# A change to a kernel

A Trainium2 kernel in raw Bass. Each change is traced through the code before it is run; then its result is given, and at the end why.

## The inputs

From the reference program:

~~~python
D_MODEL = 1024
BATCH = 1
SEQ = 512
DEPTH = 1
DEC_BATCH = 1
DEC_SEQ = 32
PAST_LEN = 256
CHUNK = 64
POOL_WIDTH = 512
POOL_GROUPS = 4
POOL_GROUP_DIM = POOL_WIDTH // POOL_GROUPS
POOL_WINDOWS = (2, 4, 8, 16)
POOL_STATE = max(POOL_WINDOWS) - 1
SB_HEADS = 8
SB_HEAD_DIM = 64
SB_WIDTH = SB_HEADS * SB_HEAD_DIM
Q_BLOCK = 128
D_FF = 4 * D_MODEL
PLE_DIM = 256
IN_WIDTH = POOL_WIDTH + 3 * SB_WIDTH + 2 * D_MODEL
EPS = 1e-6
kernel_name = "stickbreak_pool_hybrid_step"
_drawn_inputs = setup_inputs
def setup_inputs(seed: int = 0) -> dict:
    key = jax.random.key(seed)
    ks = jax.random.split(key, 24)
    f32 = jnp.float32
    def nrm(k, shape, scale):
        return jax.random.normal(k, shape, f32) * scale
    return {
        "x_prompt": nrm(ks[0], (BATCH, SEQ, D_MODEL), 1.0),
        "x_sample": nrm(ks[1], (DEC_BATCH, DEC_SEQ, D_MODEL), 1.0),
        "cache_k": nrm(ks[2], (DEPTH, DEC_BATCH, PAST_LEN, SB_HEADS, SB_HEAD_DIM), 1.0),
        "cache_v": nrm(ks[3], (DEPTH, DEC_BATCH, PAST_LEN, SB_HEADS, SB_HEAD_DIM), 1.0),
        "state_pool": nrm(ks[4], (DEPTH, DEC_BATCH, POOL_STATE, POOL_WIDTH), 1.0),
        "p_prompt": nrm(ks[5], (DEPTH, BATCH, SEQ, PLE_DIM), 1.0),
        "p_sample": nrm(ks[6], (DEPTH, DEC_BATCH, DEC_SEQ, PLE_DIM), 1.0),
        "g_mix": 1.0 + nrm(ks[7], (DEPTH, D_MODEL), 0.05),
        "w_in": nrm(ks[8], (DEPTH, D_MODEL, IN_WIDTH), D_MODEL ** -0.5),
        "b_gate": nrm(ks[9], (DEPTH, 2 * D_MODEL), 0.1),
        "w_pool_grp": nrm(ks[10], (DEPTH, POOL_GROUPS, POOL_GROUP_DIM, POOL_GROUP_DIM), POOL_GROUP_DIM ** -0.5),
        "pool_scale": 1.0 + nrm(ks[11], (DEPTH, POOL_WIDTH), 0.1),
        "w_pool_up": nrm(ks[12], (DEPTH, POOL_WIDTH, D_MODEL), POOL_WIDTH ** -0.5),
        "w_sb_up": nrm(ks[13], (DEPTH, SB_WIDTH, D_MODEL), SB_WIDTH ** -0.5),
        "w_out": nrm(ks[14], (DEPTH, D_MODEL, D_MODEL), D_MODEL ** -0.5),
        "g_mlp": 1.0 + nrm(ks[15], (DEPTH, D_MODEL), 0.05),
        "w_up": nrm(ks[16], (DEPTH, D_MODEL, D_FF), D_MODEL ** -0.5),
        "w_down": nrm(ks[17], (DEPTH, D_FF, D_MODEL), D_FF ** -0.5),
        "g_ple": 1.0 + nrm(ks[18], (DEPTH, D_MODEL), 0.05),
        "w_ple_gate": nrm(ks[19], (DEPTH, D_MODEL, D_MODEL), D_MODEL ** -0.5),
        "w_ple_proj": nrm(ks[20], (DEPTH, PLE_DIM, D_MODEL), PLE_DIM ** -0.5),
        "g_final": 1.0 + nrm(ks[21], (D_MODEL,), 0.05),
    }
def setup_inputs(seed=0):
    import zlib
    import numpy as np
    out = dict(_drawn_inputs(seed))
    spreads = {}
    factors = {'b_gate': 2.691, 'g_ple': 23.213}
    for name, (base, spread) in spreads.items():
        noise = np.random.default_rng([zlib.crc32(name.encode()), seed]).standard_normal(out[name].shape)
        drawn = base * np.exp(spread * noise) if base else spread * noise
        out[name] = __import__('jax').numpy.asarray(drawn.astype(out[name].dtype))
    for name, factor in factors.items():
        out[name] = (out[name] * factor).astype(out[name].dtype)
    return out
~~~

## The kernel

This version passes the check below. Parts that the changes do not touch are left out, as marked.

~~~python
from contextlib import ExitStack
import numpy as np
import concourse.bass as bass
from concourse import mybir
ALU = mybir.AluOpType
ACT = mybir.ActivationFunctionType
F32 = mybir.dt.float32
F32R = mybir.dt.float32r
P = 128
D_MODEL = 1024
SEQ = 512
DEC = 32
PAST = 256
TOK = SEQ + DEC
HALF = TOK // 2
HEADS = 8
DH = 64
PAIRS = HEADS * DH // P
# ... lines 19 to 21 left out
D_FF = 4 * D_MODEL
PLE = 256
EPS = 1e-6
KT = D_MODEL // P
QB = SEQ // P
S1_PER = 8
POOL_SQUARES = KT // 2
T_MIX = PAIRS * S1_PER
T_OUT = T_MIX + KT
T_MLP = T_OUT + KT
CHUNKS = D_FF // D_MODEL
T_UP = 7
T_CHUNK = 2 * T_UP + KT
T_PLE = T_MLP + CHUNKS * T_CHUNK
N_TILES = T_PLE + 2 * (T_UP + 1)
W_RING = 4
RAW_RING = 2
AHEAD = W_RING - 1
N_GRP = T_MIX
N_VS = N_GRP + GROUPS + KT // 2
N_POOL = [N_GRP + GROUPS + m + (m >= KT // 2) for m in range(KT)]
# ... lines 43 to 63 stand in the diff
        group("up", 2 * c + 1, 1)
        seq.extend((("down", c, q), q % 4, False) for q in range(KT))
    group("ple", 0, 0, "stat2")
# ... lines 67 to 73 left out
def t_down(c, q):
    return T_MLP + c * T_CHUNK + 2 * T_UP + q
def t_ple(g, s):
# ... lines 77 to 92 stand in the diff
ZS = HEADS * DEC
PADW = STATE + SEQ + STATE + DEC
# ... lines 95 to 97 left out
LOG_EXP = "natural_log_exp_and_others"
# ... lines 99 to 124 left out
STAGED = stage_results()
NTH = {name: N_OUT + i for i, (name, _, _) in enumerate(STAGED)}
# ... lines 127 to 129 left out
def taken_count(n):
    return N_OUT + sum(not by_act for _, _, by_act in STAGED[:n - N_OUT + 1])
def copied_count(n):
    return sum(by_act for _, _, by_act in STAGED[:n - N_OUT + 1])
def hybrid_step_kernel(nc, w_tiles, x_t, p_t, ck_t, cv, state_t, w_grp, vecs,
                       y_t, k_t, v_t, pool_t):
    ctx = ExitStack()
    with ctx:
        def sb(name, shape, dt=F32):
            return ctx.enter_context(nc.sbuf_tensor(name, shape, dt))
        def sem(name):
            return ctx.enter_context(nc.semaphore(name))
        xt = sb("xt", [P, KT, TOK])
        rn = sb("rn", [P, TOK])
        ev = sb("ev", [P, 3, 576])
        work = sb("work", [P, Z_COLS])
        negone = sb("negone", [P, P], F32R)
        vec = sb("vec", [P, 4 * KT + 2 * KT + GROUPS])
        invc = sb("invc", [P, STATE + 1])
        w_hi = sb("w_hi", [P, W_RING, KT, P], F32R)
        w_lo = sb("w_lo", [P, W_RING, KT, P], F32R)
        b_hi = sb("b_hi", [P, KT * TOK], F32R)
        b_base = nc.sbuf_base - KT * TOK * 4
        b_lo = sb("b_lo", [P, KT * TOK], F32R)
        raw = sb("raw", [P, RAW_RING, D_MODEL])
# ... lines 155 to 159 left out
        def at(part, name, shape, dt=F32):
            t = nc.alloc_sbuf_tensor_at(name, shape, dt, offset=place[part])
            place[part] += 4 * int(np.prod(shape[1:]))
            return t
# ... lines 164 to 177 left out
        place = [base, base + MIXER]
        u_hi = at(0, "u_hi", [P, 7, KT // 2, HALF], F32R)
# ... lines 180 to 186 stand in the diff
        g_mix, g_mlp, g_ple, g_fin, bgate, pscale = (
            vec[:, 0:KT], vec[:, KT:2 * KT], vec[:, 2 * KT:3 * KT], vec[:, 3 * KT:4 * KT],
            vec[:, 4 * KT:6 * KT], vec[:, 6 * KT:6 * KT + GROUPS])
        def halves(ap):
            return ap.rearrange("p (a c) -> p a c", a=2)
        def cols(buf, k, lo=0, hi=TOK):
# ... lines 193 to 204 left out
        QOF, KOF, VOF, SOF, GOF = 0, TOK, 2 * TOK, 2 * TOK + SEQ, KT * TOK - GROUPS * P
# ... lines 206 to 214 left out
        acc = work[:, 0:TOK]
        var = work[:, TOK:2 * TOK]
        parts = h_of[:, :, :, :].rearrange("p f n t -> p (f n t)").rearrange("p (s c) -> p s c", c=HALF)
        P_NT1, P_B11, P_B12, P_B21, P_B22, P_NT2, P_T3, P_T4 = range(8)
        def raw_buf(n):
            b = n % RAW_BUFS
            return raw[:, b, :] if b < RAW_RING else raw_more[:, b - RAW_RING, :]
        def slot(n):
            return psum[:, 2 * slot_of(n):2 * slot_of(n) + 2, 0:HALF]
        def made(g, half, token_half):
            h = h_two if g == UP_GROUPS + 1 else h_of
            return h[:, half, :, token_half * HALF:(token_half + 1) * HALF]
# ... lines 227 to 229 left out
        rn_twice = rn[:, :].unsqueeze(1).broadcast_to([P, 2, TOK])
        taken = sem("taken")
# ... lines 232 to 236 left out
        half_in = [sem("half_in0"), sem("half_in1")]
        half_hi_done = sem("half_hi_done")
# ... lines 239 to 244 stand in the diff
        uhi_done = sem("uhi_done")
        ulo_done = sem("ulo_done")
        rel_done = sem("rel_done")
        whi_done = sem("whi_done")
        wlo_done = sem("wlo_done")
        full = sem("full")
# ... lines 251 to 255 left out
        sq_done = sem("sq_done")
        sq_added = sem("sq_added")
# ... lines 258 to 288 left out
        yblo_done = sem("yblo_done")
# ... lines 290 to 293 left out
        res_done = sem("res_done")
# ... lines 295 to 302 left out
        def raw_count(n):
            b = n % RAW_BUFS
            return 16 * (n // RAW_BUFS + 1 + (T_MLP // RAW_RING - 1 + b if b < RAW_RING else 0))
        def source(t):
# ... lines 307 to 327 stand in the diff
        def _(sp):
            first = (("w", 0), ("x", 0), ("x", 1), ("w", 1), ("x", 2), ("x", 3), ("x", 4), ("w", 2), ("x", 5),
                     ("x", 6), ("x", 7))
            for what, n in first:
                if what == "x":
                    sp.dma_start(xt[:, n, :], x_t[n, :, :]).then_inc(x_in[n], 16)
                elif n < 2:
                    part = slice(n * D_MODEL // 2, (n + 1) * D_MODEL // 2)
                    sp.dma_start(raw[:, 0, part], w_tiles[0, :, part]).then_inc(half_in[n], 16)
                else:
                    sp.dma_start(raw[:, 1, :], w_tiles[1, :, :]).then_inc(raw_in[1], 16)
            with sp.Fori(1, T_MLP // RAW_RING) as r:
# ... lines 340 to 385 stand in the diff
            sp.wait_ge(out_done, 16 * KT)
        @block.gpsimd
        def _(pool):
# ... lines 389 to 402 left out
            def link(ins):
                pool_own_count[0] += 1
                ins.then_inc(pool_own, 1)
                pool.wait_ge(pool_own, pool_own_count[0])
# ... lines 407 to 444 left out
            for g in range(HEADS):
                pool.wait_ge(sp_done, g + 1)
                mask_diagonals(spm_done)
                if g % 2 == 0:
                    sums = window_sums(g // 2)
# ... lines 450 to 453 left out
                if g % 2 == 0 and g != HEADS - 2:
                    window_mean(g // 2, sums)
            new = work_s2.rearrange("p (h q) -> p h q", h=HEADS)
            for ready, done in ((sp_done, spm_done), (prob_done, pm_done)):
# ... lines 458 to 486 stand in the diff
            def split(t, i=0, per=0, left=None):
                if left is None:
                    left = results_by(t - W_RING)
                s = t % W_RING
                act.wait_ge(raw_in[t % RAW_RING], 16 * (t // RAW_RING + t % RAW_RING) + i * (16 * per // RAW_RING))
                if left is not None:
                    act.wait_ge(full, left + i * per)
                act.activation(w_hi[:, s, :, :].rearrange("p k c -> p (k c)"), raw[:, t % RAW_RING, :],
                               ACT.Copy).then_inc(whi_done, 1)
            def hi(t):
                src, landed = source(t)
# ... lines 498 to 508 left out
            def square(k, n0, m=None):
                if k >= 2:
                    act.wait_ge(sq_added, n0 + k - 1)
                act.activation(ev[:, 1 + k % 2, 0:TOK], xt[:, k if m is None else m, :], ACT.Square)\
                   .then_inc(sq_done, 1)
# ... lines 514 to 517 left out
            def tables(name):
                act.preload_act_table_set(name)
# ... lines 520 to 655 left out
            for m in range(KT):
# ... lines 657 to 659 left out
                act.activation(cols(b_hi, m), gates[:, m, :], ACT.Copy).then_inc(bhi_done, 1)
# ... lines 661 to 680 stand in the diff
                ahead(T_OUT + q)
                act.wait_ge(taken, N_OUT + q + 1)
# ... lines 683 to 694 stand in the diff
            def up_group(g):
                for s in range(T_UP):
                    n = NTH[("up", g, s)]
                    ahead(t_up(g, s))
# ... lines 699 to 714 stand in the diff
                up_group(2 * c)
                up_group(2 * c + 1)
                for q in range(KT):
# ... lines 718 to 720 left out
                    if c == CHUNKS - 1:
                        if q == 0:
                            act.wait_ge(hlo_done, 2 * UP_GROUPS)
# ... lines 724 to 734 stand in the diff
                for s in range(T_UP):
# ... lines 736 to 764 stand in the diff
            for s in kv_out:
                act.wait_ge(s, 16 * PAIRS)
        @block.tensor
        def _(pe):
# ... lines 769 to 798 left out
            B = (b_hi, b_lo)
# ... lines 800 to 819 left out
            def sums(hh, i):
                g = 2 * i + hh
                pe.wait_ge(slo_done, g + 1)
                for b in range(QB):
                    for c in range(b, QB):
                        lhs = negtri if c == b else negone
                        z = z_ps[:, Z_OFF[b] + P * (c - b):Z_OFF[b] + Z_LEN[b]]
                        for part in (b_hi, b_lo):
                            mm = pe.matmul(z, lhs[:, :], part[:, SOF + Z_OFF[c]:SOF + Z_OFF[c] + Z_LEN[c]],
                                           start=False, stop=(c == QB - 1), skip_group_check=True)
                mm.then_inc(c_done, 1)
# ... lines 831 to 963 left out
            def place_for(n):
                for m in range(n - 1, -1, -1):
                    if slot_of(m) == slot_of(n):
                        return pe.wait_ge(*taken_of(m))
            for q in range(KT):
# ... lines 969 to 971 left out
                dense(slot(n), t % W_RING, ALL, B,
                      (lambda k: (blo_done, k + 1)) if q == 0 else None).then_inc(full, 1)
            def product_of(t, n, s, made_by=None):
# ... lines 975 to 985 stand in the diff
                                           stop=(k == KT // 2 - 1 and w_part is w_lo), skip_group_check=True)
                return mm
            def statistics(name, n_squares):
                place_for(NTH[(name,)])
                pe.wait_ge(sq_added, n_squares)
                out = slot(NTH[(name,)])
                for h in range(2):
                    mm = pe.matmul(out[:, h, :], negone[:, :].bitcast(F32), acc[:, h * HALF:(h + 1) * HALF],
                                   start=True, stop=True)
                mm.then_inc(full, 1)
# ... lines 996 to 1002 stand in the diff
                    for q in range(2):
                        t, n = t_down(c, q), NTH[("down", c, q)]
                        if nth == 1:
                            weights(t)
                            place_for(n)
                        if q == 0:
                            pe.wait_ge(hlo_done, 4 * c + nth)
                        mm = dense(slot(n), t % W_RING, [(k, k) for k in ks], B, opens=(nth == 1), closes=(nth == 4))
# ... lines 1011 to 1017 left out
            for c in range(CHUNKS):
                first = c == 0
# ... lines 1020 to 1022 left out
            def embedding(q):
# ... lines 1024 to 1030 left out
                for k in range(PLE // P):
                    wk = k * (KT // 2) + q % (KT // 2)
                    for h in range(2):
                        c = slice(k * TOK + h * HALF, k * TOK + (h + 1) * HALF)
                        mm = product(slot(n)[:, h, :], w_hi[:, t % W_RING, wk, :], w_lo[:, t % W_RING, wk, :],
                                     b_hi[:, c], b_lo[:, c], k == 0, k == PLE // P - 1)
# ... lines 1037 to 1046 stand in the diff
            def link(ins):
                own[0] += 1
                ins.then_inc(dve_own, 1)
                dve.wait_ge(dve_own, own[0])
            def split(t, i=0, per=0):
                s = t % W_RING
                dve.wait_ge(whi_done, t + 1 + i * per)
                dve.tensor_tensor(w_lo[:, s, :, :].rearrange("p k c -> p (k c)"), raw[:, t % RAW_RING, :],
                                  w_hi[:, s, :, :].rearrange("p k c -> p (k c)"), ALU.subtract).then_inc(wlo_done, 1)
            def ahead(t):
                t += AHEAD
                if t < N_TILES:
                    src = source(t)[0] if t >= T_MLP else raw[:, t % RAW_RING, :]
                    dve.wait_ge(whi_done, t + 1)
# ... lines 1061 to 1066 stand in the diff
                                         in1=cols(a_hi, k), op0=ALU.mult, op1=ALU.subtract).then_inc(xlo_done, 1)
            def add_square(k, n0):
                dve.wait_ge(sq_done, n0 - POOL_SQUARES + k + 1)
                e = ev[:, 1 + k % 2, 0:TOK]
                if k == 0:
                    dve.tensor_copy(acc, e).then_inc(sq_added, 1)
                else:
                    dve.wait_ge(sq_added, n0 + k)
                    dve.tensor_tensor(acc, acc, e, ALU.add).then_inc(sq_added, 1)
# ... lines 1076 to 1269 left out
            def add_residual(n, m):
                dve.wait_ge(full, n + 1)
# ... lines 1272 to 1321 stand in the diff
                dve.tensor_tensor(b_lo[:, k * TOK:(k + 2) * TOK], made_half(g, half),
                                  b_hi[:, k * TOK:(k + 2) * TOK], ALU.subtract).then_inc(hlo_done, 1)
            def statistics(name, nth):
                dve.wait_ge(full, NTH[(name,)] + 1)
                inverse_rms(slot(NTH[(name,)]), nth, taken)
# ... lines 1327 to 1342 stand in the diff
                up_group(2 * c)
# ... lines 1344 to 1350 stand in the diff
                    add_residual(NTH[("down", c, q)], ORDER[q])
                    if c == CHUNKS - 1:
# ... lines 1353 to 1381 stand in the diff
            statistics("stat3", 4)
            for m in range(KT):
                dve.scalar_tensor_tensor(out=xt[:, m, :], in0=xt[:, m, :], scalar=g_fin[:, m:m + 1],
                                         in1=rn[:, :], op0=ALU.mult, op1=ALU.mult).then_inc(fin_done, 1)
_SHAPES = [("y_t", (KT, P, TOK)), ("k_t", (PAIRS, P, TOK)), ("v_t", (PAIRS, P, TOK)),
           ("pool_t", (2, P, GROUPS, STATE))]
def kernel(x_prompt, x_sample, cache_k, cache_v, state_pool, p_prompt, p_sample,
# ... lines 1389 to 1397 left out
        return np.concatenate([prompt, sample], axis=0).T
# ... lines 1399 to 1401 left out
     pool_scale, w_pool_up, w_sb_up, w_out, g_mlp, w_up, w_down, g_ple, w_ple_gate, w_ple_proj, g_final) = (
        np.asarray(a) for a in (x_prompt, x_sample, cache_k, cache_v, state_pool, p_prompt, p_sample, g_mix,
                                w_in, b_gate, w_pool_grp, pool_scale, w_pool_up, w_sb_up, w_out, g_mlp, w_up,
                                w_down, g_ple, w_ple_gate, w_ple_proj, g_final))
# ... lines 1406 to 1414 left out
    ordered = [P * m for m in ORDER]
    tiles += column_tiles(w_out[0], ordered)
# ... lines 1417 to 1423 stand in the diff
        return out
    def group_starts(g):
        return [[P * (4 * half + 2 * g + two) for two in range(2)] for half in range(2)]
    for c in range(CHUNKS):
        part = w_up[0][:, D_MODEL * c:D_MODEL * (c + 1)]
        for g in range(2):
            tiles += group_tiles(part, group_starts(g))
# ... lines 1431 to 1437 stand in the diff
        "x_t": rows(features_first(x_prompt[0], x_sample[0]).reshape(KT, P, TOK)),
        "p_t": rows(features_first(p_prompt[0, 0], p_sample[0, 0]).reshape(PLE // P, P, TOK).transpose(1, 0, 2)),
# ... lines 1440 to 1447 left out
    ins = [nc.dram_tensor(n, a.shape, F32, kind="ExternalInput").ap() for n, a in arrays.items()]
# ... lines 1449 to 1458 left out
~~~

## The check

Each version is built for the chip and then run in the instruction-level simulator with its race detector on. The run must end, and the outputs must be finite and agree with the reference within bounds. A version can fail by a data race, a semaphore race, a deadlock, NaN or inf, wrong values, a read of memory that it has not written, or a refusal by the build. The simulator fills memory that was never written with NaN and refuses most reads of bytes that still belong to an earlier tile.

## Change 1, to the kernel above

~~~diff
--- before.py
+++ after.py
@@ -43,21 +43,25 @@
 N_ATT = N_GRP + GROUPS + KT + 1
 N_OUT = N_ATT + KT
 ORDER = (0, 4, 1, 5, 2, 6, 3, 7)
+PROJ_ORDER = (0, 1, 4, 5, 2, 3, 6, 7)
 SIDES = ("A11", "S1", "S2", "S4", "S3", "A12", "A22")
 NT1, B11, B21, B22, NT2, T3, T4 = range(7)
 OPERAND = (B11, NT1, NT2, B22, T3, B21, T4)
 IN_X = (True, False, True, False, True, False, True)
 OPENS = (True, True, False, False, False, True, False)
-BY_ACT = (True, True, True, False, False, False, True)
-LOADS = ("A11", "A21", "A22", "A12")
+BY_ACT = (True, True, True, False, False, False, False)
 UP_GROUPS = 2 * CHUNKS
-RAW_BUFS = 8
+LOADS = ("A11", "S1", "A12", "S3", "A22")
+ADDED = {"S1": ("A21", "A22"), "S3": ("A21", "A11")}
+MADE_IN = {"S2": "A11", "S4": "S1"}
+QUARTERS = ("A11", "A21", "A22", "A12")
+RAW_BUFS = 10
 def stage_results():
     seq = [(("out", q), result_slot(N_OUT + q), False) for q in range(KT)]
     def group(stage, g, pair, stat=None):
         for s in range(T_UP):
             seq.append(((stage, g, s), 2 * pair + (not IN_X[s]), BY_ACT[s]))
-            if s == 1 and stat:
+            if s == 2 and stat:
                 seq.append(((stat,), 2 * (1 - pair), False))
     for c in range(CHUNKS):
         group("up", 2 * c, 0, "stat1" if c == 0 else None)
@@ -77,16 +81,31 @@
     return T_PLE + g * (T_UP + 1) + s
 def t_group(g, s):
     return t_up(g, s) if g < UP_GROUPS else t_ple(g - UP_GROUPS, s)
-def group_load(g, what):
-    n = LOADS.index(what)
+def staged_loads():
+    seq = []
+    for c in range(CHUNKS):
+        for g in (2 * c, 2 * c + 1):
+            seq.extend((g, what) for what in LOADS)
+        seq.extend(("down", c, q) for q in range(KT))
+    seq.extend((UP_GROUPS, what) for what in LOADS)
+    seq.extend(("p", k) for k in range(PLE // P))
+    seq.append(("proj", 0))
+    seq.extend((UP_GROUPS + 1, what) for what in LOADS)
+    seq.append(("proj", 1))
+    return seq
+STAGED_LOADS = staged_loads()
+LOAD = {name: n for n, name in enumerate(STAGED_LOADS)}
+def quarter_tile(g, what):
     if g < UP_GROUPS:
-        return 16 * (g // 2) + 4 * (g % 2) + n
-    return 16 * CHUNKS + 7 * (g - UP_GROUPS) + n
-def down_load(c, q):
-    return 16 * c + 8 + q
-LOAD_P = 16 * CHUNKS + 4
-LOAD_PROJ = (LOAD_P + 2, LOAD_P + 7)
-N_LOADS = LOAD_P + 8
+        return T_MLP + 16 * (g // 2) + 4 * (g % 2) + QUARTERS.index(what)
+    return T_MLP + 16 * CHUNKS + 5 * (g - UP_GROUPS) + QUARTERS.index(what)
+def stored_tile(name):
+    if name[0] == "down":
+        return T_MLP + 16 * name[1] + 8 + name[2]
+    if name[0] == "proj":
+        return T_MLP + 16 * CHUNKS + 5 * name[1] + 4
+    g, what = name
+    return quarter_tile(g, ADDED[what][0] if what in ADDED else what)
 Z_OFF = (0, 512, 1024, 896)
 Z_LEN = tuple(SEQ - P * b for b in range(QB))
 Z_COLS = sum(Z_LEN)
@@ -180,7 +199,6 @@
         u_lo = at(0, "u_lo", [P, 7, KT // 2, HALF], F32R)
         h_of = at(0, "h_of", [P, 2, 2, TOK])
         raw_more = at(1, "raw_more", [P, RAW_BUFS - RAW_RING, D_MODEL])
-        s_of = at(1, "s_of", [P, 2, D_MODEL])
         assert place[0] == base + MIXER and place[1] <= base + MIXER + ATTEND
         h_two = nc.alloc_sbuf_tensor_at("h_two", [P, 2, 2, TOK], F32, offset=b_base + 4 * TOK * 4)
         psum = ctx.enter_context(nc.psum_tensor("psum", [P, 8, 512], F32))
@@ -239,6 +257,8 @@
         half_lo_done = sem("half_lo_done")
         raw_in = [sem(f"raw_in{s}") for s in range(RAW_BUFS)]
         sum_done = sem("sum_done")
+        s1_in = [sem("s1_in0"), sem("s1_in1")]
+        s3_in = [sem("s3_in0"), sem("s3_in1")]
         copied = sem("copied")
         xg_done = sem("xg_done")
         t_done = sem("t_done")
@@ -307,21 +327,21 @@
             if t < T_PLE:
                 c, j = divmod(t - T_MLP, T_CHUNK)
                 if j >= 2 * T_UP:
-                    n = down_load(c, j - 2 * T_UP)
+                    n = LOAD[("down", c, j - 2 * T_UP)]
                     return raw_buf(n), (raw_in[n % RAW_BUFS], raw_count(n))
                 g, side = 2 * c + j // T_UP, SIDES[j % T_UP]
             else:
                 g, j = divmod(t - T_PLE, T_UP + 1)
                 if j == T_UP:
-                    n = LOAD_PROJ[g]
+                    n = LOAD[("proj", g)]
                     return raw_buf(n), (raw_in[n % RAW_BUFS], raw_count(n))
                 g, side = UP_GROUPS + g, SIDES[j]
-            if side in LOADS:
-                n = group_load(g, side)
-                return raw_buf(n), (raw_in[n % RAW_BUFS], raw_count(n))
-            nth = ("S1", "S2", "S3", "S4").index(side)
-            buf = (s_of[:, 0, :], s_of[:, 1, :], raw_buf(group_load(g, "A21")), raw_buf(group_load(g, "A11")))[nth]
-            return buf, (sum_done, 4 * g + nth + 1)
+            n = LOAD[(g, MADE_IN.get(side, side))]
+            if side in MADE_IN:
+                return raw_buf(n), (sum_done, 2 * g + (1 if side == "S2" else 2))
+            if side in ADDED:
+                return raw_buf(n), ((s1_in if side == "S1" else s3_in)[g % 2], 16 * (g // 2 + 1))
+            return raw_buf(n), (raw_in[n % RAW_BUFS], raw_count(n))
         block = ctx.enter_context(nc.Block())
         N_CONST = STATE + 1 + 5
         @block.sync
@@ -340,46 +360,26 @@
                 for s in range(RAW_RING):
                     sp.wait_ge(wlo_done, r * RAW_RING + (s - RAW_RING + 1))
                     sp.dma_start(raw[:, s, :], w_tiles[r * RAW_RING + s, :, :]).then_inc(raw_in[s], 16)
-            def load(n, tile):
-                sp.dma_start(raw_buf(n), w_tiles[tile, :, :]).then_inc(raw_in[n % RAW_BUFS], 16)
-            def group_loads(g, tile):
-                for what in LOADS:
-                    n = group_load(g, what)
-                    if n < RAW_RING:
-                        sp.wait_ge(wlo_done, T_MLP - RAW_RING + n + 1)
-                    elif n < RAW_BUFS:
-                        sp.wait_ge(yblo_done, 2)
+            def wait_free(n):
+                if n < RAW_RING:
+                    sp.wait_ge(wlo_done, T_MLP - RAW_RING + n + 1)
+                elif n < RAW_BUFS:
+                    sp.wait_ge(yblo_done, 2)
+                else:
+                    name = STAGED_LOADS[n - RAW_BUFS]
+                    if name[0] == "down":
+                        sp.wait_ge(wlo_done, t_down(name[1], name[2]) + 1)
+                    elif name[1] == "A11":
+                        sp.wait_ge(sum_done, 2 * name[0] + 2)
                     else:
-                        sp.wait_ge(wlo_done, freed(n) + 1)
-                    load(n, tile)
-                    tile += 1
-                return tile
-            def freed(n):
-                old = n - RAW_BUFS
-                c, j = divmod(old, 16)
-                if c == CHUNKS:
-                    return t_group(UP_GROUPS, SIDES.index(("S4", "S3", "A22", "A12")[j]))
-                if j < 8:
-                    return t_group(2 * c + j // 4, SIDES.index(("S4", "S3", "A22", "A12")[j % 4]))
-                return t_down(c, j - 8)
-            tile = T_MLP
-            for c in range(CHUNKS):
-                tile = group_loads(2 * c, tile)
-                tile = group_loads(2 * c + 1, tile)
-                for q in range(KT):
-                    sp.wait_ge(wlo_done, freed(down_load(c, q)) + 1)
-                    load(down_load(c, q), tile)
-                    tile += 1
-            tile = group_loads(UP_GROUPS, tile)
-            for k in range(PLE // P):
-                n = LOAD_P + k
-                sp.wait_ge(wlo_done, freed(n) + 1)
-                sp.dma_start(raw_buf(n)[:, 0:TOK], p_t[:, k, :]).then_inc(raw_in[n % RAW_BUFS], 16)
-            sp.wait_ge(wlo_done, freed(LOAD_PROJ[0]) + 1)
-            load(LOAD_PROJ[0], tile)
-            tile = group_loads(UP_GROUPS + 1, tile + 1)
-            sp.wait_ge(wlo_done, freed(LOAD_PROJ[1]) + 1)
-            load(LOAD_PROJ[1], tile)
+                        g, what = name
+                        sp.wait_ge(wlo_done, t_group(g, SIDES.index("S4" if what == "S1" else what)) + 1)
+            for n, name in enumerate(STAGED_LOADS):
+                wait_free(n)
+                if name[0] == "p":
+                    sp.dma_start(raw_buf(n)[:, 0:TOK], p_t[:, name[1], :]).then_inc(raw_in[n % RAW_BUFS], 16)
+                else:
+                    sp.dma_start(raw_buf(n), w_tiles[stored_tile(name), :, :]).then_inc(raw_in[n % RAW_BUFS], 16)
             for k in range(KT):
                 sp.wait_ge(fin_done, k + 1)
                 sp.dma_start(y_t[k, :, :], xt[:, k, :]).then_inc(out_done, 16)
@@ -458,29 +458,14 @@
                 pool.wait_ge(ready, HEADS + 1)
                 pool.affine_select(out=new, in_=new, compare_op=ALU.is_gt, fill=0.0,
                                    base=0, pattern=[[0, HEADS], [1, DEC]], channel_multiplier=-1).then_inc(done, 1)
-            def sums(g):
-                w = {what: raw_buf(group_load(g, what)) for what in LOADS}
-                landed = {what: (raw_in[group_load(g, what) % RAW_BUFS], raw_count(group_load(g, what)))
-                          for what in LOADS}
-                pool.wait_ge(*landed["A21"])
-                pool.wait_ge(*landed["A22"])
-                if g:
-                    pool.wait_ge(wlo_done, t_group(g - 1, SIDES.index("S1")) + 1)
-                else:
-                    pool.wait_ge(yblo_done, 2)
-                pool.tensor_tensor(s_of[:, 0, :], w["A21"], w["A22"], ALU.add).then_inc(sum_done, 1)
-                pool.wait_ge(*landed["A11"])
-                pool.wait_ge(sum_done, 4 * g + 1)
-                if g:
-                    pool.wait_ge(wlo_done, t_group(g - 1, SIDES.index("S2")) + 1)
-                pool.tensor_tensor(s_of[:, 1, :], s_of[:, 0, :], w["A11"], ALU.add).then_inc(sum_done, 1)
-                pool.tensor_tensor(w["A21"], w["A21"], w["A11"], ALU.add).then_inc(sum_done, 1)
-                pool.wait_ge(*landed["A12"])
-                pool.wait_ge(sum_done, 4 * g + 3)
-                pool.wait_ge(wlo_done, t_group(g, SIDES.index("A11")) + 1)
-                pool.tensor_tensor(w["A11"], s_of[:, 1, :], w["A12"], ALU.add).then_inc(sum_done, 1)
+            def second_half(g, what, done):
+                n = LOAD[(g, what)]
+                pool.wait_ge(raw_in[n % RAW_BUFS], raw_count(n))
+                pool.dma_start(raw_buf(n), w_tiles[quarter_tile(g, ADDED[what][1]), :, :], accum_op=ALU.add)\
+                    .then_inc(done, 16)
             for g in range(UP_GROUPS + 2):
-                sums(g)
+                second_half(g, "S1", s1_in[g % 2])
+                second_half(g, "S3", s3_in[g % 2])
         @block.scalar
         def _(act):
             act.dma_start(vec[:, :], vecs).then_inc(vec_in, 16)
@@ -661,20 +646,25 @@
             tables(LOG_EXP)
             def operand_hi(nth, q, g):
                 m, j = ORDER[q], ORDER[q] % 4
-                first = P_B11 if m < 4 else P_B21
-                of = 8 * nth + q
-                if q >= 2:
-                    act.wait_ge(ulo_done, of - 1)
-                act.activation(parts[:, first:first + 2, :], halves(xt[:, m, :]), ACT.Copy, scale=g[:, m:m + 1])\
-                   .then_inc(xg_done, 1)
-                square(q, (nth + 1) * KT, m)
-                act.wait_ge(t_done, of + 1)
+                of = 3 * (KT // 2 * nth + j)
                 if m < 4:
+                    if j:
+                        act.wait_ge(ulo_done, of)
+                    act.activation(parts[:, P_B11:P_B12 + 1, :], halves(xt[:, m, :]), ACT.Copy, scale=g[:, m:m + 1])\
+                       .then_inc(xg_done, 1)
+                    act.wait_ge(t_done, of + 1)
                     act.activation(u_hi[:, NT1:B11 + 1, j, :], parts[:, P_NT1:P_B11 + 1, :], ACT.Copy)\
                        .then_inc(uhi_done, 1)
                 else:
-                    act.activation(u_hi[:, B21:T4 + 1, j, :], parts[:, P_B21:P_T4 + 1, :], ACT.Copy)\
+                    act.activation(parts[:, P_B21:P_B22 + 1, :], halves(xt[:, m, :]), ACT.Copy, scale=g[:, m:m + 1])\
+                       .then_inc(xg_done, 1)
+                    act.wait_ge(t_done, of + 2)
+                    act.activation(u_hi[:, B21:NT2 + 1, j, :], parts[:, P_B21:P_NT2 + 1, :], ACT.Copy)\
                        .then_inc(uhi_done, 1)
+                    act.wait_ge(t_done, of + 3)
+                    act.activation(u_hi[:, T3:T4 + 1, j, :], parts[:, P_T3:P_T4 + 1, :], ACT.Copy)\
+                       .then_inc(uhi_done, 1)
+                square(q, (nth + 1) * KT, m)
             act.wait_ge(full, N_OUT)
             act.wait_ge(blo_done, KT)
             for q in range(KT):
@@ -683,12 +673,17 @@
                 operand_hi(0, q, g_mlp)
             def copy_quarter(g, n, s):
                 act.wait_ge(full, n + 1)
-                half, token_half, sign = {"A11": (0, 0, 1.0), "S1": (1, 1, -1.0), "S2": (0, 1, 1.0),
-                                          "A22": (1, 0, -1.0)}[SIDES[s]]
-                act.activation(made(g, half, token_half), slot(n), ACT.Copy, scale=sign).then_inc(copied, 1)
+                half, token_half = {"A11": (0, 0), "S1": (1, 1), "S2": (0, 1)}[SIDES[s]]
+                act.activation(made(g, half, token_half), slot(n), ACT.Copy).then_inc(copied, 1)
+            def half_made(g, half):
+                if half == 0:
+                    act.wait_ge(rel_done, 2 * g + 2)
+                else:
+                    n = NTH[("up" if g < UP_GROUPS else "ple", g % UP_GROUPS, SIDES.index("A22"))]
+                    act.wait_ge(taken, taken_count(n))
             def hidden_hi(g, half):
                 h = made_half(g, half)
-                act.wait_ge(rel_done, 2 * g + half + 1)
+                half_made(g, half)
                 k = 4 * half + 2 * (g % 2)
                 act.activation(b_hi[:, k * TOK:(k + 2) * TOK], h, ACT.Square).then_inc(hhi_done, 1)
                 act.activation(h, h, ACT.Square).then_inc(hhi_done, 1)
@@ -699,16 +694,14 @@
                     if g % 2 == 1 and s == 0:
                         hidden_hi(g - 1, 1)
                     if g == 0 and s == 0:
-                        act.wait_ge(t_done, KT)
-                    if g == 0 and s == 1:
-                        act.wait_ge(ulo_done, KT)
+                        act.wait_ge(ulo_done, 3 * KT // 2)
                     if g and s < 2:
                         act.wait_ge(hlo_done, 2 * g - 1 + s)
                     if s == T_UP - 1:
                         hidden_hi(g, 0)
                     if BY_ACT[s]:
                         copy_quarter(g, n, s)
-                    if g == 0 and s == 2:
+                    if g == 0 and s == 3:
                         act.wait_ge(taken, taken_count(NTH[("stat1",)]))
                         root(2)
             for c in range(CHUNKS):
@@ -724,11 +717,11 @@
                         act.wait_ge(taken, taken_count(NTH[("down", c, q)]))
                         operand_hi(1, q, g_ple)
             def embedding_hi(k):
-                n = LOAD_P + k
+                n = LOAD[("p", k)]
                 act.wait_ge(raw_in[n % RAW_BUFS], raw_count(n))
                 act.activation(b_hi[:, k * TOK:(k + 1) * TOK], raw_buf(n)[:, 0:TOK], ACT.Copy).then_inc(pt_done, 1)
             def gate_sigmoid(g, half):
-                act.wait_ge(rel_done, 2 * (UP_GROUPS + g) + half + 1)
+                half_made(UP_GROUPS + g, half)
                 h = made_half(UP_GROUPS + g, half)
                 act.activation(h, h, ACT.Sigmoid).then_inc(psig_done, 1)
             for g in range(2):
@@ -736,29 +729,27 @@
                     n = NTH[("ple", g, s)]
                     ahead(t_ple(g, s))
                     if g == 0 and s == 0:
-                        act.wait_ge(t_done, 2 * KT)
-                    if g == 0 and s == 1:
-                        act.wait_ge(ulo_done, 2 * KT)
-                    if s == T_UP - 1:
-                        gate_sigmoid(g, 0)
-                    if BY_ACT[s]:
-                        copy_quarter(UP_GROUPS + g, n, s)
-                    if g == 0 and s == 2:
+                        act.wait_ge(ulo_done, 3 * KT)
+                    if g == 0 and s == 3:
                         act.wait_ge(taken, taken_count(NTH[("stat2",)]))
                         root(3)
                         tables(SIGMOID)
                         embedding_hi(0)
                         embedding_hi(1)
-                    if g == 1 and s < 4:
+                    if g == 1 and s < KT // 2:
                         act.wait_ge(res_done, s + 1)
-                        square(s, 3 * KT, ORDER[s])
+                        square(s, 3 * KT, PROJ_ORDER[s])
+                    if s == T_UP - 1:
+                        gate_sigmoid(g, 0)
+                    if BY_ACT[s]:
+                        copy_quarter(UP_GROUPS + g, n, s)
                 ahead(t_ple(g, T_UP))
                 gate_sigmoid(g, 1)
-                if g == 1:
-                    tables(LOG_EXP)
-                    for q in range(KT // 2, KT):
-                        act.wait_ge(res_done, q + 1)
-                        square(q, 3 * KT, ORDER[q])
+            tables(LOG_EXP)
+            for q in range(KT // 2, KT):
+                m = PROJ_ORDER[q]
+                act.wait_ge(res_done, q + 1)
+                act.activation(h_two[:, m // 4, m % 2, :], xt[:, m, :], ACT.Square).then_inc(sq_done, 1)
             act.wait_ge(taken, taken_count(NTH[("stat3",)]))
             root(4)
             act.wait_ge(pool_out, 32)
@@ -975,11 +966,11 @@
                 weights(t)
                 place_for(n)
                 out, op = slot(n), OPERAND[s]
-                for two in range(2):
-                    for k in range(KT // 2):
-                        if made_by is not None and two == 0:
-                            pe.wait_ge(ulo_done, made_by + 2 * k + (1 if op in (B11, NT1) else 2))
-                        for w_part, u_part in ((w_hi, u_hi), (w_hi, u_lo), (w_lo, u_hi)):
+                for k in range(KT // 2):
+                    if made_by is not None:
+                        pe.wait_ge(ulo_done, made_by + 3 * k + (1 if op in (B11, NT1) else 3 if op in (T3, T4) else 2))
+                    for w_part, u_part in ((w_hi, u_hi), (w_hi, u_lo), (w_lo, u_hi)):
+                        for two in range(2):
                             mm = pe.matmul(out[:, two, :], w_part[:, t % W_RING, 2 * k + two, :],
                                            u_part[:, op, k, :], start=(OPENS[s] and k == 0 and w_part is w_hi
                                                                        and u_part is u_hi),
@@ -996,7 +987,7 @@
             def group_of(stage, g, tiles, made_by=None, stat=None, n_squares=0):
                 for s in range(T_UP):
                     product_of(tiles + s, NTH[(stage, g, s)], s, made_by).then_inc(full, 1)
-                    if s == 1 and stat:
+                    if s == 2 and stat:
                         statistics(stat, n_squares)
             def down(c):
                 for ks, nth in (((0, 1), 1), ((4, 5), 2), ((2, 3), 3), ((6, 7), 4)):
@@ -1037,10 +1028,22 @@
                 mm.then_inc(full, 1)
             for g in range(2):
                 first = g == 0
-                group_of("ple", g, t_ple(g, 0), KT if first else None, "stat2" if first else None, 3 * KT)
+                group_of("ple", g, t_ple(g, 0), 3 * KT // 2 if first else None, "stat2" if first else None, 3 * KT)
                 for q in range(KT // 2):
                     embedding(KT // 2 * g + q)
-            statistics("stat3", 4 * KT)
+            n = NTH[("stat3",)]
+            place_for(n)
+            for q in range(KT // 2 - 1, KT):
+                m = PROJ_ORDER[q]
+                if q < KT // 2:
+                    pe.wait_ge(sq_added, 3 * KT + KT // 2)
+                else:
+                    pe.wait_ge(sq_done, 4 * KT - POOL_SQUARES - (KT - 1 - q))
+                squares = acc if q < KT // 2 else h_two[:, m // 4, m % 2, :]
+                for h in range(2):
+                    mm = pe.matmul(slot(n)[:, h, :], negone[:, :].bitcast(F32), squares[:, h * HALF:(h + 1) * HALF],
+                                   start=(q == KT // 2 - 1), stop=(q == KT - 1), skip_group_check=True)
+            mm.then_inc(full, 1)
         @block.vector
         def _(dve):
             own = [0]
@@ -1061,6 +1064,28 @@
                     dve.tensor_tensor(w_lo[:, t % W_RING, :, :].rearrange("p k c -> p (k c)"), src,
                                       w_hi[:, t % W_RING, :, :].rearrange("p k c -> p (k c)"), ALU.subtract)\
                        .then_inc(wlo_done, 1)
+                    if T_MLP <= t:
+                        weight_sum(t)
+            def weight_sum(t):
+                if t < T_PLE:
+                    c, j = divmod(t - T_MLP, T_CHUNK)
+                    g, s = 2 * c + j // T_UP, j % T_UP
+                    if j >= 2 * T_UP:
+                        return
+                else:
+                    g, s = divmod(t - T_PLE, T_UP + 1)
+                    g += UP_GROUPS
+                    if s == T_UP:
+                        return
+                a11, s1, a12 = (raw_buf(LOAD[(g, what)]) for what in ("A11", "S1", "A12"))
+                if SIDES[s] == "S1":
+                    dve.wait_ge(wlo_done, t + 1)
+                    dve.tensor_tensor(a11, s1, a11, ALU.add).then_inc(sum_done, 1)
+                elif SIDES[s] == "S2":
+                    n = LOAD[(g, "A12")]
+                    dve.wait_ge(raw_in[n % RAW_BUFS], raw_count(n))
+                    dve.wait_ge(sum_done, 2 * g + 1)
+                    dve.tensor_tensor(s1, a11, a12, ALU.add).then_inc(sum_done, 1)
             def input_lo(k, g, n0):
                 dve.wait_ge(xhi_done, n0 + k + 1)
                 dve.scalar_tensor_tensor(out=cols(a_lo, k), in0=xt[:, k, :], scalar=g[:, k:k + 1],
@@ -1272,50 +1297,63 @@
                 dve.tensor_tensor(halves(xt[:, m, :]), slot(n), halves(xt[:, m, :]), ALU.add).then_inc(taken, 1)
             def operand_lo(nth, q):
                 m, j = ORDER[q], ORDER[q] % 4
-                of = 8 * nth + q
-                dve.wait_ge(xg_done, of + 1)
+                of = 3 * (KT // 2 * nth + j)
+                def low(first, last, at, made):
+                    dve.wait_ge(uhi_done, made)
+                    dve.tensor_tensor(u_lo[:, first:last + 1, j, :], parts[:, at:at + last - first + 1, :],
+                                      u_hi[:, first:last + 1, j, :], ALU.subtract).then_inc(ulo_done, 1)
+                dve.wait_ge(xg_done, KT * nth + q + 1)
                 if m < 4:
                     dve.tensor_tensor(parts[:, P_NT1, :], parts[:, P_B11, :], parts[:, P_B12, :], ALU.subtract)\
                        .then_inc(t_done, 1)
-                    add_square(q, (nth + 1) * KT)
-                    dve.wait_ge(uhi_done, of + 1)
-                    dve.tensor_tensor(u_lo[:, NT1:B11 + 1, j, :], parts[:, P_NT1:P_B11 + 1, :],
-                                      u_hi[:, NT1:B11 + 1, j, :], ALU.subtract).then_inc(ulo_done, 1)
+                    low(NT1, B11, P_NT1, of + 1)
                 else:
-                    link(dve.scalar_tensor_tensor(out=parts[:, P_NT2, :], in0=parts[:, P_B22, :], scalar=-1.0,
-                                                  in1=parts[:, P_NT1, :], op0=ALU.mult, op1=ALU.subtract))
+                    dve.scalar_tensor_tensor(out=parts[:, P_NT2, :], in0=parts[:, P_B22, :], scalar=-1.0,
+                                             in1=parts[:, P_NT1, :], op0=ALU.mult, op1=ALU.subtract)\
+                       .then_inc(t_done, 1)
                     link(dve.tensor_tensor(parts[:, P_T3, :], parts[:, P_B22, :], parts[:, P_B12, :], ALU.subtract))
+                    dve.wait_ge(t_done, of + 2)
                     dve.scalar_tensor_tensor(out=parts[:, P_T4, :], in0=parts[:, P_NT2, :], scalar=-1.0,
                                              in1=parts[:, P_B21, :], op0=ALU.mult, op1=ALU.subtract)\
                        .then_inc(t_done, 1)
-                    add_square(q, (nth + 1) * KT)
-                    dve.wait_ge(uhi_done, of + 1)
-                    dve.tensor_tensor(u_lo[:, B21:T4 + 1, j, :], parts[:, P_B21:P_T4 + 1, :],
-                                      u_hi[:, B21:T4 + 1, j, :], ALU.subtract).then_inc(ulo_done, 1)
+                    low(B21, NT2, P_B21, of + 2)
+                    low(T3, T4, P_T3, of + 3)
+                add_square(q, (nth + 1) * KT)
             for q in range(KT):
                 ahead(T_OUT + q)
                 add_residual(N_OUT + q, ORDER[q])
                 operand_lo(0, q)
             def add_quarter(g, n, s):
-                half, token_half, op = {"S4": (0, 1, ALU.add), "S3": (1, 1, ALU.subtract),
-                                        "A12": (0, 0, ALU.add)}[SIDES[s]]
+                half, token_half = {"S4": (0, 1), "S3": (1, 1), "A12": (0, 0)}[SIDES[s]]
                 stage = STAGED[n - N_OUT][0][0]
                 c = made(g, half, token_half)
                 dve.wait_ge(copied, copied_count(NTH[(stage, g % UP_GROUPS, 2)]))
                 dve.wait_ge(full, n + 1)
-                dve.tensor_tensor(c, c, slot(n), op).then_inc(taken, 1)
-            def scaled(g, half, relu):
+                dve.tensor_tensor(c, c, slot(n), ALU.add).then_inc(taken, 1)
+            rn_of = [rn[:, i * HALF:(i + 1) * HALF].unsqueeze(1).broadcast_to([P, 2, HALF]) for i in range(2)]
+            def scaled_first(g):
                 stage = "up" if g < UP_GROUPS else "ple"
-                if half == 0:
-                    dve.wait_ge(taken, taken_count(NTH[(stage, g % UP_GROUPS, 5)]))
-                else:
-                    dve.wait_ge(copied, copied_count(NTH[(stage, g % UP_GROUPS, 6)]))
+                dve.wait_ge(taken, taken_count(NTH[(stage, g % UP_GROUPS, SIDES.index("A12"))]))
                 h = h_two if g == UP_GROUPS + 1 else h_of
-                if relu:
-                    dve.scalar_tensor_tensor(out=h[:, half, :, :], in0=h[:, half, :, :], scalar=0.0, in1=rn_twice,
+                if g < UP_GROUPS:
+                    dve.scalar_tensor_tensor(out=h[:, 0, :, :], in0=h[:, 0, :, :], scalar=0.0, in1=rn_twice,
                                              op0=ALU.max, op1=ALU.mult).then_inc(rel_done, 1)
                 else:
-                    dve.tensor_tensor(h[:, half, :, :], h[:, half, :, :], rn_twice, ALU.mult).then_inc(rel_done, 1)
+                    dve.tensor_tensor(h[:, 0, :, :], h[:, 0, :, :], rn_twice, ALU.mult).then_inc(rel_done, 1)
+            def scaled_second(g, side):
+                stage = "up" if g < UP_GROUPS else "ple"
+                n = NTH[(stage, g % UP_GROUPS, SIDES.index(side))]
+                relu = (0.0, ALU.min) if g < UP_GROUPS else (-1.0, ALU.mult)
+                if side == "S3":
+                    c, i = made(g, 1, 1), 1
+                    dve.wait_ge(taken, taken_count(n))
+                    dve.scalar_tensor_tensor(out=c, in0=c, scalar=relu[0], in1=rn_of[i],
+                                             op0=relu[1], op1=ALU.mult).then_inc(rel_done, 1)
+                else:
+                    c, i = made(g, 1, 0), 0
+                    dve.wait_ge(full, n + 1)
+                    dve.scalar_tensor_tensor(out=c, in0=slot(n), scalar=relu[0], in1=rn_of[i],
+                                             op0=relu[1], op1=ALU.mult).then_inc(taken, 1)
             def hidden_lo(g, half):
                 k = 4 * half + 2 * (g % 2)
                 dve.wait_ge(hhi_done, 2 * (2 * g + half + 1))
@@ -1327,16 +1365,18 @@
             def up_group(g):
                 for s in range(T_UP):
                     if s == 0 and g % 2 == 1:
-                        scaled(g - 1, 1, True)
+                        scaled_second(g - 1, "A22")
                     ahead(t_up(g, s))
                     if s == 0 and g % 2 == 1:
                         hidden_lo(g - 1, 1)
-                    if s == 2 and g == 0:
+                    if s == 3 and g == 0:
                         statistics("stat1", 2)
-                    if not BY_ACT[s]:
+                    if SIDES[s] in ("S4", "S3", "A12"):
                         add_quarter(g, NTH[("up", g, s)], s)
+                    if SIDES[s] == "S3":
+                        scaled_second(g, "S3")
                     if SIDES[s] == "A12":
-                        scaled(g, 0, True)
+                        scaled_first(g)
                     if s == T_UP - 1:
                         hidden_lo(g, 0)
             for c in range(CHUNKS):
@@ -1344,7 +1384,7 @@
                 up_group(2 * c + 1)
                 for q in range(KT):
                     if q == 0:
-                        scaled(2 * c + 1, 1, True)
+                        scaled_second(2 * c + 1, "A22")
                     ahead(t_down(c, q))
                     if q == 0:
                         hidden_lo(2 * c + 1, 1)
@@ -1353,29 +1393,32 @@
                         operand_lo(1, q)
             def embedding_lo(k):
                 dve.wait_ge(pt_done, k + 1)
-                dve.tensor_tensor(b_lo[:, k * TOK:(k + 1) * TOK], raw_buf(LOAD_P + k)[:, 0:TOK],
+                dve.tensor_tensor(b_lo[:, k * TOK:(k + 1) * TOK], raw_buf(LOAD[("p", k)])[:, 0:TOK],
                                   b_hi[:, k * TOK:(k + 1) * TOK], ALU.subtract).then_inc(ptlo_done, 1)
             def embedded(q):
-                m, g, n = ORDER[q], q // (KT // 2), NTH[("proj", q)]
+                m, g, n = PROJ_ORDER[q], q // (KT // 2), NTH[("proj", q)]
                 h = (h_two if g else h_of)[:, m // 4, m % 2, :]
                 dve.wait_ge(psig_done, 2 * g + m // 4 + 1)
                 dve.wait_ge(full, n + 1)
                 dve.tensor_tensor(halves(h), slot(n), halves(h), ALU.mult).then_inc(taken, 1)
                 dve.wait_ge(taken, taken_count(n))
                 dve.tensor_tensor(xt[:, m, :], xt[:, m, :], h, ALU.add).then_inc(res_done, 1)
-                add_square(q, 3 * KT)
             for g in range(2):
                 for s in range(T_UP):
                     ahead(t_ple(g, s))
-                    if s == 2 and g == 0:
+                    if s == 3 and g == 0:
                         statistics("stat2", 3)
-                        embedding_lo(0)
-                        embedding_lo(1)
-                    if not BY_ACT[s]:
+                    if s in (4, 5) and g == 0:
+                        embedding_lo(s - 4)
+                    if s < KT // 2 and g == 1:
+                        add_square(s, 3 * KT)
+                    if SIDES[s] in ("S4", "S3", "A12"):
                         add_quarter(UP_GROUPS + g, NTH[("ple", g, s)], s)
+                    if SIDES[s] == "S3":
+                        scaled_second(UP_GROUPS + g, "S3")
                     if SIDES[s] == "A12":
-                        scaled(UP_GROUPS + g, 0, False)
-                scaled(UP_GROUPS + g, 1, False)
+                        scaled_first(UP_GROUPS + g)
+                scaled_second(UP_GROUPS + g, "A22")
                 ahead(t_ple(g, T_UP))
                 for q in range(KT // 2):
                     embedded(KT // 2 * g + q)
@@ -1417,7 +1460,7 @@
     def group_tiles(w, starts):
         quarters = {"A11": (0, 0), "A21": (1, 0), "A22": (1, 1), "A12": (0, 1)}
         out = []
-        for what in LOADS:
+        for what in QUARTERS:
             half, k_half = quarters[what]
             c = np.concatenate([w[:, a:a + P] for a in starts[half]], axis=1)[k_half * D_MODEL // 2:][:D_MODEL // 2]
             out.append(c.reshape(KT // 2, P, 2 * P).transpose(1, 0, 2).reshape(P, KT * P))
@@ -1431,7 +1474,7 @@
         tiles += column_tiles(w_down[0, D_MODEL * c:D_MODEL * (c + 1)], ordered)
     for g in range(2):
         tiles += group_tiles(w_ple_gate[0], group_starts(g))
-        c = np.stack([w_ple_proj[0][:, P * m:P * (m + 1)] for m in ORDER[4 * g:4 * g + 4]], axis=1)
+        c = np.stack([w_ple_proj[0][:, P * m:P * (m + 1)] for m in PROJ_ORDER[4 * g:4 * g + 4]], axis=1)
         tiles.append(c.reshape(PLE // P, P, KT // 2, P).transpose(1, 0, 2, 3).reshape(P, KT * P))
     arrays = {
         "w_tiles": np.stack(tiles),
~~~

### Trace

1. The diff, in order.
- Constants: `PROJ_ORDER`, `BY_ACT[6]` now False, `LOADS` of five, `RAW_BUFS` 10, statistic placed after s == 2.
- Load table: `STAGED_LOADS`, `LOAD`, `stored_tile` replace `group_load` and `freed`.
- SBUF: `s_of` goes; `raw_more` grows from 6 to 8 buffers. Semaphores `s1_in`, `s3_in` and eight more-indexed `raw_in` become ten.
- `source` and the SP loop: new counts and `wait_free`.
- Pool: `sums` becomes two accumulating DMAs per group.
- ACT and DVE: `operand_hi`/`operand_lo` in three parts per pair; `weight_sum` on DVE; negated second half; last statistic fed by PE from `acc` and `h_two`.
- PE: k-outer product loop, new `ulo_done` counts, hand-written stat3.
- Host: `QUARTERS` and `PROJ_ORDER` tile packing.

2. Space. Old region 1 held 6 + 2 rows of 1024 floats; the new holds 8. The printed assert sees the same `place[1]`. The buffers once called `s_of` also waited `yblo_done` 2, and n = 2..9 still do.

3. Load numbering. A chunk has 5 + 5 + 8 = 18 loads. Group 0: n = 0..4; group 1: 5..9; down: 10..17; group 2: 18..22. Chunk 3 starts at 54, group 8 at 72, p at 77 and 78, proj0 79, group 9 at 80..84, proj1 85. `wait_free` looks at n − 10, so at most 75: no "p" or "proj" name is ever looked up. Stored tiles: 16 per chunk, then 5 per gate group, as the host packs them.

4. Are buffers freed too early? n = 10 reuses (0, A11) after `sum_done` 2. That increment comes from `a11 + a12` into s1, the last reader of a11; the S2 low part precedes it on the strictly FIFO DVE queue, and ACT's S2 copy precedes that through `whi_done`. n = 11 reuses S1 after the S4 low part. n = 12 reuses A12 after its own low part, which follows the sum reading it. Closed.

5. DVE sums. At S1, `dve.wait_ge(wlo_done, t + 1)` covers the low parts that read a11 and s1; ACT's reads are covered by `whi_done`. At S2, `raw_in` of A12 and `sum_done` 2g+1 are waited before s1 is overwritten. ACT reads S2 from a11 after 2g+1 and S4 from s1 after 2g+2; DVE's own low parts follow ACT by `whi_done`. Last trip g = 9: counts 19 and 20, as `source` asks.

6. Accumulating DMAs. The Trainium skill's DMA page says an accumulate is SWDGE only and reads its destination then writes later, so the earlier DMA's semaphore must be waited. `pool.wait_ge(raw_in[n % RAW_BUFS], raw_count(n))` does that, in fp32 on both sides. Could two DMAs on `s1_in[0]` be in flight? Group 2's S1 is n = 19, loaded only after (1, A22)'s low part, which is after ACT waited `s1_in[0]` at 16. For g = 8, n = 73 waits (7, A22). Odd g: n = 6 then 24, which waits n = 14, down(0,4). No mixing.

7. Load deadlock. ACT runs three tiles ahead. During down(0,6) it asks for (2, S1), n = 19; its waits ended in group 1. At T_OUT + 7, S2 needs `sum_done` 1, issued by DVE in `ahead(T_OUT + 6)`. At t_up(0,0), S4 needs 2, issued in DVE's `ahead(T_OUT + 7)`. Pool takes S1 before S3, the order SP loads them. No cycle.

8. Algebra and signs. S1 = A21+A22, S2 = S1+A11, S3 = A21+A11, S4 = S2+A12. With NT1 = B11−B12, NT2 = −B22−NT1, T3 = B22−B12, T4 = −NT2−B21: C12 = A11·B11 + S2·NT2 + S1·NT1 + S4·B22, while A11·B11 + S2·NT2 + S3·T3 + S1·NT1 is −C22 and + A22·T4 is −C21. So the second half is held negated. `ALU.min` with 0 then squaring gives the relu square; the gate uses `(-1.0, ALU.mult)`. Copy signs all become plus, consistently.

9. Result order. A22 is now counted in `taken`. DVE takes A12, then A22 at the head of the next odd group, the down stage or after the gate loop, before later results. `rel_done` gets two per group (S3, A12), so 2g+2 means both. `half_made(g, 1)` waits A22's `taken`, issued before DVE's `ahead`, so ACT is not held. `scaled_second` takes one PSUM operand, which the PSUM page allows, with shape [P, 2, HALF] throughout.

10. Statistic at s == 2/3. PE issues A11, S1, S2, stat, as the table lists; DVE takes stat before S4; ACT runs root in s == 3 after its `ahead`. Is rn ready for the earlier S3 scaling at s == 4? `inverse_rms` is left out, but DVE runs it at s == 3, before that scaling, and its write of `rn` is taken to be linked there. Closed.

11. Operand counts. Per j, `t_done`, `uhi_done` and `ulo_done` each rise by 3, `xg_done` by 2. For j = 1, nth = 0, of = 3: ACT waits `ulo_done` 3 before rewriting parts, t_done 4, 5, 6 afterwards. T3 is linked before T4's increment, so `t_done` of+3 covers both. PE waits made_by + 3k + 1, 2 or 3 matching NT1/B11, B21..NT2, T3/T4; made_by 12 for the gate. ACT waits 12 and 24 before reusing `h_of`. ACT's square comes last and DVE's `add_square` comes last, so neither blocks the other. The first group's made_by line is left out.

12. Product loop. `start` is set once per bank (k = 0, hi·hi, each `two`), and `two` selects a separate bank, so no zero region is cleared twice.

13. Last statistic. `PROJ_ORDER[4:]` = 2, 3, 6, 7 maps to `h_two[m // 4, m % 2]`, exactly group 9's tiles. ACT overwrites each after `res_done` q+1, when DVE has read it. `sq_done` ends at 3·8 − 4 + 8 = 28; PE waits 25..28. `acc` is waited at `sq_added` 28. Squares 0..3 are made by ACT at g = 1, s = 0..3 after `res_done` 1..4 and added by DVE in the same steps. Host packing and `embedding` share the order.

14. No fault is found. The riskiest access is the accumulating DMA into the ring buffer; the `raw_in` wait before it and the `s1_in`/`s3_in` counts after it close it. What remains uncertain lies in left-out lines and in the builder's handling of `accum_op`. The forecast is a pass.

Verdict before the run: it passes the check (chance of passing: 80 in 100).

### Result

The version passed the check.

## Why change 1 passed

A near version failed with a data race:

~~~text
RaceCondition: Single-core race (core 0)
WRITE(raw) without proper synchronization with prior op READ(raw) which is DVE instruction #259, but this WRITE is only synchronized with DVE instructions through #258. The current op is SDMA packets on HWDGE queue of SP (qSPDynamicHW) engines 0,1,2,3,4,5,6,7,8,9,10,11,12,13,14,15 (#67 on engine 0).
Prior Instruction I-8216 : DVE TensorTensor wait:S[sum_done]>=1 out=[dt.float32@raw_set+1024:[[2048, 128], [1, 1024]]] in=[dt.float32@raw_set:[[2048, 128], [1, 1024]], dt.float32@raw_more_66_set:[[8192, 128], [1, 1024]]] op=AluOpType.add  update:S[sum_done]++1
[cut]
~~~

From that version to this one:

~~~diff
--- before.py
+++ after.py
@@ -369,10 +369,10 @@
                     name = STAGED_LOADS[n - RAW_BUFS]
                     if name[0] == "down":
-                        t = t_down(name[1], name[2])
+                        sp.wait_ge(wlo_done, t_down(name[1], name[2]) + 1)
+                    elif name[1] == "A11":
+                        sp.wait_ge(sum_done, 2 * name[0] + 2)
                     else:
                         g, what = name
-                        last = {"A11": "S2", "S1": "S4"}.get(what, what)
-                        t = t_group(g, SIDES.index(last))
-                    sp.wait_ge(wlo_done, t + 1)
+                        sp.wait_ge(wlo_done, t_group(g, SIDES.index("S4" if what == "S1" else what)) + 1)
             for n, name in enumerate(STAGED_LOADS):
                 wait_free(n)
~~~

The tightest spot is the reuse of the A11 ring buffer. Load n = 10 lands where (0, A11), n = 0, lay. That buffer also becomes S2, so it has two late DVE readers: the low-part subtract of S2, which posts `wlo_done`, and then, later in the same `ahead`, `dve.tensor_tensor(s1, a11, a12, ALU.add).then_inc(sum_done, 1)`. This version waits for the second: `sp.wait_ge(sum_done, 2 * name[0] + 2)`.

The near version set `last = {"A11": "S2", ...}` and waited only `wlo_done`, that is, the S2 low part. The message fits exactly. The prior read is a DVE `TensorTensor` add with `wait:S[sum_done]>=1`, reading `raw` (n = 0) and `raw_more` (n = 2, A12) and writing `raw_set+1024` (n = 1, S1). It is #259, and the SP write is synchronized only through #258, likely that low part.

The rule comes from the message: the overwriting DMA must be ordered after the last reader, and a semaphore posted by an earlier DVE instruction does not cover a later one. S1 and A12 keep `wlo_done` safely: S4's low part and A12's own low part both come after the sums that touch them.

The trace in hindsight. The forecast was right. Step 4 decided it: it named `a11 + a12` as "the last reader of a11", after the S2 low part, with `sum_done` 2 as the release.

Step 8 is false in "and + A22·T4 is −C21" as chained: −C21 is A11·B11 + S2·NT2 + S3·T3 + A22·T4, without S1·NT1. The code agrees, since A22 accumulates in the slot that never held S1·NT1.

Step 10 argued about `rn` with `inverse_rms` and `root` left out; step 11 noted an unseen `made_by` line. The pass settles both doubts and the `accum_op` doubt for the checker; on the chip, not run. Step 14 ranked the accumulating DMA riskiest, while the near failure lay at the A11 release.

To carry over. When a staging buffer gains an in-place derived use, find the last instruction that reads it, and check that the reload is ordered after it, for instance by a wait on that instruction's own semaphore or that of a later compute instruction on the same engine.
